# A change to a kernel

A Trainium2 kernel in Tile. Each change is traced through the code before it is run; then its result is given, and at the end why.

## The inputs

From the reference program:

~~~python
D_MODEL = 1024
BATCH = 1
SEQ = 1024
DEPTH = 1
GRID_W = 64
CTX_LEN = 256
D_MIX = D_MODEL
D_CONV = D_MIX // 2
CONV_HEADS = 8
CONV_HEAD_DIM = D_CONV // CONV_HEADS
D_CONV_H = (CONV_HEADS // 2) * CONV_HEAD_DIM
D_SSM = D_MIX - D_CONV
SSM_GROUP = 16
SSM_GROUPS = D_SSM // SSM_GROUP
SSM_STATE = 64
D_IN = 3 * D_CONV + D_SSM
D_FF = 2816
N_MOD = 9
EPS = 1e-6
DT_MIN = 1e-3
DT_MAX = 1e-1
kernel_name = "hymba_style_conv_s5_macaron_dit_block"
_drawn_inputs = setup_inputs
def setup_inputs(seed: int = 0) -> dict:
    key = jax.random.key(seed)
    ks = iter(jax.random.split(key, 40))
    f32 = jnp.float32
    def nrm(shape, scale):
        return scale * jax.random.normal(next(ks), shape, f32)
    def gain(shape):
        return 1.0 + nrm(shape, 0.05)
    L = DEPTH
    G, P, H = SSM_GROUPS, SSM_STATE, SSM_GROUP
    return {
        'x': nrm((BATCH, SEQ, D_MODEL), 1.0),
        'c': nrm((BATCH, D_MODEL), 1.0),
        'ctx': nrm((BATCH, CTX_LEN, D_MODEL), 1.0),
        'c_ctx': nrm((D_MODEL,), 1.0),
        'w_ada': nrm((L, D_MODEL, N_MOD * D_MODEL), 0.5 * D_MODEL ** -0.5),
        'b_ada': nrm((L, N_MOD * D_MODEL), 0.02),
        'ffn1_g_pre': gain((L, D_MODEL)),
        'ffn1_g_post': gain((L, D_MODEL)),
        'ffn1_w_gu': nrm((L, D_MODEL, 2 * D_FF), D_MODEL ** -0.5),
        'ffn1_w_down': nrm((L, D_FF, D_MODEL), D_FF ** -0.5),
        'mix_g_pre': gain((L, D_MODEL)),
        'mix_g_post': gain((L, D_MODEL)),
        'w_in': nrm((L, D_MODEL, D_IN), D_MODEL ** -0.5),
        'conv_w': nrm((L, 3, D_CONV), 3 ** -0.5),
        'ssm_lam_re': -0.5 + nrm((L, 2, G, P), 0.01),
        'ssm_lam_im': math.pi * jnp.arange(P, dtype=f32) + nrm((L, 2, G, P), 0.01),
        'ssm_log_dt': jax.random.uniform(next(ks), (L, 2, G), f32, math.log(DT_MIN), math.log(DT_MAX)),
        'ssm_b_re': nrm((L, 2, G, P, H), H ** -0.5),
        'ssm_b_im': nrm((L, 2, G, P, H), H ** -0.5),
        'ssm_c_re': nrm((L, 2, G, H, P), 0.5),
        'ssm_c_im': nrm((L, 2, G, H, P), 0.5),
        'ssm_d': nrm((L, D_SSM), 0.5),
        'w_glu': nrm((L, D_SSM, D_SSM), D_SSM ** -0.5),
        'b_glu': nrm((L, D_SSM), 0.02),
        'w_out': nrm((L, D_MIX, D_MODEL), D_MIX ** -0.5),
        'ffn2_g_pre': gain((L, D_MODEL)),
        'ffn2_g_post': gain((L, D_MODEL)),
        'ffn2_w_gu': nrm((L, D_MODEL, 2 * D_FF), D_MODEL ** -0.5),
        'ffn2_w_down': nrm((L, D_FF, D_MODEL), D_FF ** -0.5),
    }
def setup_inputs(seed=0):
    import zlib
    import numpy as np
    out = dict(_drawn_inputs(seed))
    spreads = {}
    factors = {'ctx': 173.64,
     'c_ctx': 41.032,
     'ffn1_g_pre': 4.784,
     'ffn1_g_post': 6.721,
     'mix_g_post': 3.53,
     'ssm_lam_re': 200.0,
     'b_glu': 55.137,
     'ffn2_g_pre': 5.712,
     'ffn2_g_post': 7.574,
     'w_glu': 2.683,
     'ssm_lam_im': 3.648,
     'ssm_log_dt': 4.189,
     'ssm_b_re': 4.015,
     'ssm_b_im': 3.853,
     'ssm_c_re': 4.018,
     'ssm_c_im': 4.025}
    for name, (base, spread) in spreads.items():
        noise = np.random.default_rng([zlib.crc32(name.encode()), seed]).standard_normal(out[name].shape)
        drawn = base * np.exp(spread * noise) if base else spread * noise
        out[name] = jnp.asarray(drawn.astype(out[name].dtype))
    for name, factor in factors.items():
        out[name] = (out[name] * factor).astype(out[name].dtype)
    return out
~~~

## The kernel

This version passes the check below. Parts that the changes do not touch are left out, as marked.

~~~python
import math
from contextlib import ExitStack
import concourse.bass as bass
import concourse.tile as tile
from concourse import mybir
from concourse.masks import make_identity
F32 = mybir.dt.float32
F32R = mybir.dt.float32r
I32 = mybir.dt.int32
AF = mybir.ActivationFunctionType
OP = mybir.AluOpType
AX = mybir.AxisListType
P = 128
D = 1024
KT = D // P
DFF = 2816
NF = DFF // P
NT = 1024
NC = 256
EPS = 1e-6
G = 32
PAIRS = G // 2
H = 16
T8 = 8
CL = NT // T8
CC = NC // T8
CS = CC + CL
PI = math.pi
BO, CO, EO, TO = 0, 512, 1024, 1664
PW = 1920
class Kernel:
    def __init__(self, tc, es, ins, out):
        self.tc = tc
        self.nc = tc.nc
        self.es = es
        self.i = ins
        self.out = out
        self.n = 0
        self.fill = None
    def nm(self, base):
        self.n += 1
        return f"{base}_{self.n}"
    def pool(self, name, bufs=1, **kw):
        return self.es.enter_context(self.tc.tile_pool(name=name, bufs=bufs, **kw))
    def t(self, pool, shape, tag, dt=F32, bufs=None):
        kw = {} if bufs is None else {"bufs": bufs}
        return pool.tile(shape, dt, tag=tag, name=self.nm(tag), **kw)
    def ps(self):
        return self.psum.tile([P, 512], F32, tag="ps", name=self.nm("ps"))
    def step(self, n=1):
        for _ in range(n):
            if self.fill is not None:
                try:
                    next(self.fill)
                except StopIteration:
                    self.fill = None
    def drain(self):
        while self.fill is not None:
            self.step()
    def load(self, dst, src):
        self.nc.sync.dma_start(dst, src)
    def tr(self, dst, src, n):
        self.nc.tensor.matmul(dst, src, self.ident[:n, :n], start=True, stop=True)
    def split(self, hi, lo, src):
        self.nc.scalar.activation(hi, src, AF.Copy)
        self.nc.vector.tensor_tensor(lo, src, hi.bitcast(F32), OP.subtract)
    def mul(self, o, a, b, e=None):
        (e or self.nc.vector).tensor_tensor(o, a, b, OP.mult)
    def add(self, o, a, b, e=None):
        (e or self.nc.vector).tensor_tensor(o, a, b, OP.add)
    def sub(self, o, a, b, e=None):
        (e or self.nc.vector).tensor_tensor(o, a, b, OP.subtract)
    def ts(self, o, a, s1, s2=None, op0=OP.mult, op1=OP.add):
        if s2 is None:
            self.nc.vector.tensor_scalar(o, a, s1, None, op0=op0)
        else:
            self.nc.vector.tensor_scalar(o, a, s1, s2, op0=op0, op1=op1)
    def stt(self, o, a, s, b, op0, op1):
        self.nc.vector.scalar_tensor_tensor(o, a, s, b, op0=op0, op1=op1)
    def setup(self):
# ... lines 81 to 83 left out
        self.psum = self.pool("psum", bufs=8, space=bass.MemoryType.PSUM)
        self.sm = self.pool("sm", bufs=8)
        self.wp = self.pool("wp", bufs=2)
        self.tp = self.pool("tp", bufs=6)
        self.hp = self.pool("hp", bufs=16)
        dr = self.dr
        self.x1d = self.t(dr, [T8, CL, D], "x1d")
# ... lines 91 to 95 left out
        self.ud = self.t(dr, [G * H, T8, CL], "ud")
# ... lines 97 to 106 left out
        pt = self.ps()
# ... lines 108 to 121 left out
        pt = self.ps()
# ... lines 123 to 142 left out
        self.modc = {}
    def ada_load(self, mod, kt, pool, tag):
        w = self.t(pool, [P, D], tag)
        self.load(w, self.i["w_ada"][0, kt * P : (kt + 1) * P, mod * D : (mod + 1) * D])
        return w
    def ada_acc(self, acc, w, kt, cond):
        s = self.scol[:, 8 * cond + kt : 8 * cond + kt + 1]
        if kt == 0:
            self.ts(acc, w, s)
        else:
            self.stt(acc, w, s, acc, OP.mult, OP.add)
    def ada_col(self, acc, mod, cond):
        nc = self.nc
        tmp = self.t(self.tp, [P, D], "t")
        nc.vector.transpose(tmp, acc)
        red = self.t(self.sm, [P, 32], "sm")
        nc.vector.tensor_reduce(
            red, tmp.rearrange("p (b j) -> p b j", j=32), axis=AX.X, op=OP.add
        )
        pt = self.ps()
        nc.tensor.matmul(pt[:, :32], self.sel, red, start=True, stop=True)
        col = self.t(self.cp, [P, KT], f"mod{mod}_{cond}")
        for q in range(4):
            r = slice(32 * q, 32 * q + 32)
            self.add(
                col[r, :],
                pt[r, :32].rearrange("p (k q) -> p q k", q=4)[:, q, :],
                self.b_ada(mod)[r, :],
            )
        self.modc[mod, cond] = col
        return col
    def ada_scale(self, mod, cond, k):
        col = self.modc[mod, cond]
        self.stt(col, col, 1.0, self.gpre(k), OP.add, OP.mult)
    def ada_gate(self, mod, cond, k, half, slot):
        col = self.modc[mod, cond]
        self.stt(col, col, 0.5 if half else 1.0, self.gpost(k), OP.mult, OP.mult)
        pt = self.ps()
        self.tr(pt[:KT, :P], col, P)
        row = self.t(self.tp, [KT, P], "t")
        self.nc.vector.tensor_copy(row, pt[:KT, :P])
        self.load(self.rowd[slot][:, :], row)
    def gate_tile(self, slot):
        g = self.t(self.tp, [P, D], "gate", bufs=1)
        self.load(
            g, self.rowd[slot].rearrange("k p -> (k p)").partition_broadcast(P)
        )
        return g
    def ada_mod(self, mod, conds):
        accs = [self.t(self.tp, [P, D], "t") for _ in conds]
        for kt in range(KT):
            w = self.ada_load(mod, kt, self.tp, "t")
            for a, cond in zip(accs, conds):
                self.ada_acc(a, w, kt, cond)
            yield
        for a, cond in zip(accs, conds):
            self.ada_col(a, mod, cond)
        yield
    def rsq(self, ss):
        v = self.t(self.sm, [P, 1], "sv")
        self.ts(v, ss, 1.0 / D, EPS)
        y = self.t(self.sm, [P, 1], "sy")
        yi = self.t(self.sm, [P, 1], "sy", dt=I32)
        self.nc.vector.tensor_scalar(
            yi, v.bitcast(I32), 1, None, op0=OP.logical_shift_right
        )
        self.nc.vector.tensor_scalar(
            y.bitcast(I32), yi, -1.0, 1597463007.0, op0=OP.mult, op1=OP.add
        )
        for _ in range(3):
            q = self.t(self.sm, [P, 1], "sq")
            self.stt(q, y, y, v, OP.mult, OP.mult)
            self.ts(q, q, -0.5, 1.5)
            z = self.t(self.sm, [P, 1], "sy")
            self.mul(z, y, q)
            y = z
        return y
    def sumsq(self, src):
        ss = self.t(self.sm, [P, 1], "ss")
        junk = self.t(self.tp, [P, D], "t2", dt=mybir.dt.bfloat16, bufs=3)
        self.nc.scalar.activation(junk, src, AF.Square, accum_out=ss)
        return ss
    def prenorm(self, xs, a, b, hi, lo):
        nc = self.nc
        n = len(xs)
        dg = self.t(self.tp, [P, n, P], "t2", bufs=3)
        for k, xt in enumerate(xs):
            r = self.rsq(self.sumsq(xt))
            self.ts(dg[:, k, :], self.ident, r)
        for kt in range(KT):
            pt = self.ps()
            for k, xt in enumerate(xs):
                nc.tensor.matmul(
                    pt[:, k * P : (k + 1) * P],
                    xt[:, kt * P : (kt + 1) * P],
                    dg[:, k, :],
                    start=True,
                    stop=True,
                )
            h = self.t(self.tp, [P, 512], "t2", bufs=3)
            h = h[:, : n * P]
            nc.scalar.activation(
                h, pt[:, : n * P], AF.Identity, scale=a[:, kt : kt + 1], bias=b[:, kt : kt + 1]
            )
            nc.vector.tensor_copy(hi(kt), h)
            self.sub(lo(kt), h, hi(kt).bitcast(F32))
    def postnorm(self, y, gate, xsrc):
        r = self.rsq(self.sumsq(y))
        xr = self.t(self.tp, [P, D], "t")
        self.load_block(xr, xsrc)
        self.stt(y, y, r, gate, OP.mult, OP.mult)
        self.add(y, y, xr)
    def load_block(self, dst, src):
        if isinstance(src, list):
            for k, s in enumerate(src):
                self.load(dst[32 * k : 32 * k + 32, :], s)
        else:
            self.load(dst, src)
    def wcols(self, w, c0, alt=None):
        raw = self.t(self.wp, [P, KT, P], "wr", bufs=4)
        self.load(raw, w[:, c0 : c0 + P].rearrange("(k p) n -> p k n", p=P))
        if alt is None:
            hi = self.t(self.wp, [P, KT, P], "wh", dt=F32R)
            lo = self.t(self.wp, [P, KT, P], "wl", dt=F32R)
        else:
            hi = self.t(alt[0], [P, KT, P], alt[1], dt=F32R)
            lo = self.t(alt[0], [P, KT, P], alt[1], dt=F32R)
        self.split(hi, lo, raw)
        return hi, lo
    def wrows(self, w, r0, alt=None):
        raw = self.t(self.wp, [P, D], "wr", bufs=4)
        self.load(raw, w[r0 : r0 + P, :])
        if alt is None:
            hi = self.t(self.wp, [P, D], "wh", dt=F32R)
            lo = self.t(self.wp, [P, D], "wl", dt=F32R)
        else:
            hi = self.t(alt[0], [P, D], alt[1], dt=F32R)
            lo = self.t(alt[0], [P, D], alt[1], dt=F32R)
        self.split(hi, lo, raw)
        return hi, lo
    def proj(self, pt, w, hi, lo, nk=KT):
        nc = self.nc
        for kt in range(nk):
            wh, wl = w[0][:, kt, :], w[1][:, kt, :]
            nc.tensor.matmul(pt, wh, hi(kt), start=kt == 0, stop=False)
            nc.tensor.matmul(pt, wh, lo(kt), start=False, stop=False)
            nc.tensor.matmul(pt, wl, hi(kt), start=False, stop=kt == nk - 1)
    def ffn_g(self, wgu, hi, lo, ntok, sget, fills, alt=None):
        nc = self.nc
        n = min(512, ntok)
        nh = ntok // n
        todo = []
        f = 0
        if alt is not None and nh == 2:
            todo = [(0, 0), (1, 0), (0, 1), (1, 1)]
            f = 2
        todo += [(g, h) for g in range(f, NF) for h in range(nh)]
        ws = {}
        for f, h in todo:
            if f not in ws:
                self.step(fills)
                ws[f] = [
                    self.wcols(wgu, f * P + q * DFF, alt if f == 1 else None) for q in range(2)
                ]
            cs = slice(h * n, (h + 1) * n)
            pg, pu = self.ps(), self.ps()
            self.proj(pg[:, :n], ws[f][0], lambda k: hi(k)[:, cs], lambda k: lo(k)[:, cs])
            self.proj(pu[:, :n], ws[f][1], lambda k: hi(k)[:, cs], lambda k: lo(k)[:, cs])
            sg = self.t(self.tp, [P, 512], "t2", bufs=3)
            nc.scalar.activation(sg[:, :n], pg[:, :n], AF.Silu)
            self.mul(sget(f)[:, cs], sg[:, :n], pu[:, :n])
    def ffn_d(self, wd, sget, t0, ntb, sspool, epilogue, fills=0):
        nc = self.nc
        n = ntb * P
        acc = [[self.ps() for _ in range(2)] for _ in range(ntb)]
        def mm(tb, k, w, ss):
            sh = ss[:, 0, tb * P : (tb + 1) * P]
            sl = ss[:, 1, tb * P : (tb + 1) * P]
            for l, r, st, sp in ((sh, w[0], True, False), (sh, w[1], False, False), (sl, w[0], False, True)):
                for q in range(2):
                    nc.tensor.matmul(
                        acc[tb][q],
                        l,
                        r[:, q * 512 : (q + 1) * 512],
                        start=st and k == 0,
                        stop=sp and k == NF - 1,
                    )
        last = []
        for k in range(NF):
            self.step(fills)
            w = self.wrows(wd, k * P)
            pool, tag = sspool(k)
            ss = self.t(pool, [P, 2, n], tag, dt=F32R)
            self.split(ss[:, 0, :], ss[:, 1, :], sget(k)[:, t0 * P : t0 * P + n])
            if k < NF - 2:
                for tb in range(ntb):
                    mm(tb, k, w, ss)
            else:
                last.append((k, w, ss))
        ys = []
        for tb in range(ntb):
            for k, w, ss in last:
                mm(tb, k, w, ss)
        for tb in range(ntb):
            y = self.t(self.tp, [P, D], "t")
            nc.scalar.activation(y[:, :512], acc[tb][0], AF.Copy)
            nc.vector.tensor_copy(y[:, 512:], acc[tb][1])
            ys.append(y)
            epilogue(t0 + tb, y)
        return ys
# ... lines 353 to 388 left out
    def cmul(self, orr, oi, ar, ai, br, bi, t1, e=None):
        self.mul(orr, ar, br, e)
        self.mul(t1, ai, bi, e)
        self.sub(orr, orr, t1, e)
        self.mul(oi, ar, bi, e)
        self.mul(t1, ai, br, e)
        self.add(oi, oi, t1, e)
    def s5_prep(self, pool, tag):
        nc, i = self.nc, self.i
        pl = nc.gpsimd
        slot = lambda shape: self.t(pool, shape, tag)
        arena = slot([P, D])
        used = [0]
        def A(n):
            v = arena[:, used[0] : used[0] + n]
            used[0] += n
            assert used[0] <= D
            return v
# ... lines 407 to 415 left out
        pt = self.ps()
# ... lines 417 to 444 left out
        for lo, n, m in ((2, 1, 1), (3, 2, 2), (5, 4, 4)):
# ... lines 446 to 514 left out
        ct = slot([P, 2, 32, H])
# ... lines 516 to 588 left out
        self.add(lag0, lag0, kt_[0:16, 1].rearrange("p a n -> p (a n)"))
        for t in range(T8):
            r = slice(t * H, t * H + H)
            if t < 7:
                self.load(self.gd[:, :, 14 - t], kt_[r, 0].rearrange("p a (q k) -> p (a q) k", q=2))
            if t > 0:
                self.load(self.gd[:, :, 7 - t], kt_[r, 1].rearrange("p a (q k) -> p (a q) k", q=2))
        self.load(self.gd[:, :, 7], lag0.rearrange("p (g k) -> p g k", k=H))
        yield
        for t in range(T8):
            r = slice(t * H, t * H + H)
            self.load(self.td[r], self.gd[:, :, 7 - t : 15 - t].rearrange("h g l k -> h g (l k)"))
        yield
        for d in range(2):
            for o in range(2):
                dps = slice(16 * d + 8 * o, 16 * d + 8 * o + 8)
                mr, mi, xt = slot([P, 8, T8, H]), slot([P, 8, T8, H]), slot([P, 8, T8, H])
                if d == 0:
                    pr, pi = pw[:, 0, 1:9, dps], pw[:, 1, 1:9, dps]
                else:
                    pr, pi = pw[:, 0, 8:0:-1, dps], pw[:, 1, 8:0:-1, dps]
                shp = [P, 8, T8, H]
                prb = pr.rearrange("p t a -> p a t").unsqueeze(3).to_broadcast(shp)
                pib = pi.rearrange("p t a -> p a t").unsqueeze(3).to_broadcast(shp)
                cr_ = ct[:, 0, dps, :].unsqueeze(2).to_broadcast(shp)
                ci_ = ct[:, 1, dps, :].unsqueeze(2).to_broadcast(shp)
                self.mul(mr, cr_, prb, pl)
                self.mul(xt, ci_, pib, pl)
                self.add(mr, mr, xt, pl)
                yield
                self.mul(mi, ci_, prb, pl)
                self.mul(xt, cr_, pib, pl)
                self.sub(mi, mi, xt, pl)
                for r, m in ((0, mr), (1, mi)):
                    c0 = CO + 256 * d + 128 * r
                    self.load(pdv[:, 8 * o : 8 * o + 8, c0 : c0 + P], m.rearrange("p a t h -> p a (t h)"))
                yield
        for r in range(2):
            for d in range(2):
                c0 = EO + 320 * d + 160 * r
                self.load(pdv[:, :, c0 : c0 + 32], e32[r][:, 16 * d : 16 * d + 16, :])
        for b in range(8):
            dps = slice(4 * b, 4 * b + 4)
            d, a0 = b // 4, 4 * (b % 4)
            er, ei, xt = slot([P, 4, 4, 32]), slot([P, 4, 4, 32]), slot([P, 4, 4, 32])
            er, ei, xt = er[:], ei[:], xt[:]
            shp = [P, 4, 4, 32]
            x0 = e32[0][:, dps, :].unsqueeze(2).to_broadcast(shp)
            x1 = e32[1][:, dps, :].unsqueeze(2).to_broadcast(shp)
            v0 = v[:, 0, 1:5, dps].rearrange("p m a -> p a m").unsqueeze(3).to_broadcast(shp)
            v1 = v[:, 1, 1:5, dps].rearrange("p m a -> p a m").unsqueeze(3).to_broadcast(shp)
            self.cmul(er, ei, x0, x1, v0, v1, xt, pl)
            for r, m in ((0, er), (1, ei)):
                c0 = EO + 320 * d + 160 * r + 32
                self.load(pdv[:, a0 : a0 + 4, c0 : c0 + P], m.rearrange("p a m n -> p a (m n)"))
            yield
    def u_ctx(self, hi, lo):
        for j in range(4):
            w = self.wcols(self.i["w_in"][0], 1536 + P * j)
            pt = self.ps()
            self.proj(pt[:, :NC], w, hi, lo)
            u = self.t(self.tp, [P, NC], "t2", bufs=3)
            self.nc.scalar.activation(u, pt[:, :NC], AF.Copy)
            self.load(self.ucd[j * P : (j + 1) * P].rearrange("p t c -> p (t c)"), u)
    def u_lat(self, hi, lo, ut):
        win = self.i["w_in"][0]
        for b in range(2):
            ws = [self.wcols(win, 1536 + P * (2 * b + j)) for j in range(2)]
            us = [self.t(self.tp, [P, NT], "t") for _ in range(2)]
            for h in range(2):
                cs = slice(512 * h, 512 * h + 512)
                for j in range(2):
                    pt = self.ps()
                    self.proj(pt, ws[j], lambda k: hi(k)[:, cs], lambda k: lo(k)[:, cs])
                    self.nc.scalar.activation(us[j][:, cs], pt, AF.Copy)
            for j in range(2):
                m = 2 * b + j
                r = slice(m * P, m * P + P)
                self.load(self.ud[r].rearrange("p t c -> p (t c)"), us[j])
                src = self.ud[r].rearrange("(g h) t c -> t h g c", h=H)
                for t in range(T8):
                    self.load(ut[t * H : t * H + H, 8 * m : 8 * m + 8, CC : CC + CL], src[t])
    def s5_pair(self, pool, a, ut, yps):
        nc, pl = self.nc, self.nc.gpsimd
        pt = self.t(pool, [P, PW], "pt", bufs=2)
        self.load(pt[:, :TO], self.pd[a])
        self.load(pt[:, TO:].rearrange("p (q n) -> p q n", q=2), self.td[:, 2 * a : 2 * a + 2, :])
        sv = []
        for d in range(2):
            bt = self.ps()
            bv = bt[:, :320].rearrange("p (r n) -> p r n", r=2)
            for q in range(2):
                g = 2 * a + q
                rhs = ut[:, g, 0:CS] if d == 0 else ut[:, g, CS + CC - 1 : CC - 1 : -1]
                for r in range(2):
                    c0 = BO + 256 * d + 128 * r + 64 * q
                    nc.tensor.matmul(
                        bv[64 * q : 64 * q + 64, r, :], pt[:, c0 : c0 + 64], rhs, start=True, stop=True
                    )
            e0 = EO + 320 * d
            er, ei = pt[:, e0 : e0 + CS], pt[:, e0 + CS : e0 + 2 * CS]
            b2 = lambda v: v.unsqueeze(1).to_broadcast([P, 2, v.shape[1]])
            p1 = self.t(pool, [P, 2, CS], "p1")
            p2 = self.t(pool, [P, 2, CS], "p2")
            z = self.t(pool, [P, 2, CS], "z")
            self.mul(p1, bv, b2(er))
            self.mul(p2, bv, b2(ei))
            self.add(z[:, 0], p1[:, 0], p2[:, 1])
            self.sub(z[:, 1], p1[:, 1], p2[:, 0])
            w = self.t(pool, [P, 2, CS], "w", bufs=2)
            r8 = self.r8[:, 16 * d + a : 16 * d + a + 1].to_broadcast([P, CS])
            for r in range(2):
                nc.vector.tensor_tensor_scan(
                    w[:, r], r8, z[:, r], 0.0, op0=OP.mult, op1=OP.add
                )
            ws = w[:, :, CC - 1 : CS - 1]
            q1 = self.t(pool, [P, 2, CL], "q1")
            q2 = self.t(pool, [P, 2, CL], "q2")
            s = self.t(pool, [P, 2, CL], f"s{d}", bufs=2)
            self.mul(q1, ws, b2(er[:, CC - 1 : CS - 1]), pl)
            self.mul(q2, ws, b2(ei[:, CC - 1 : CS - 1]), pl)
            self.sub(s[:, 0], q1[:, 0], q2[:, 1], pl)
            self.add(s[:, 1], q1[:, 1], q2[:, 0], pl)
            sv.append(s)
        for q in range(2):
            o = yps[q][:, (a % 4) * CL : (a % 4) * CL + CL]
            nc.tensor.matmul(o, pt[:, TO + P * q : TO + P * q + P], ut[:, 2 * a + q, CC : CC + CL], start=True, stop=False)
            rp = slice(64 * q, 64 * q + 64)
            for d in range(2):
                for r in range(2):
                    c0 = CO + 256 * d + 128 * r
                    s = sv[d][rp, r, :] if d == 0 else sv[d][rp, r, ::-1]
                    nc.tensor.matmul(
                        o, pt[rp, c0 : c0 + P], s, start=False, stop=d == 1 and r == 1
                    )
    def s5_out(self, pool, j, yps, zp):
        nc = self.nc
        ye = self.t(pool, [P, 4, 2, CL], "ye")
        for q in range(2):
            nc.scalar.activation(ye[:, :, q, :], yps[q].rearrange("p (a c) -> p a c", c=CL), AF.Copy)
        ydf = self.yd.rearrange("t h g c -> (t h) g c")
        self.load(ydf[:, 8 * j : 8 * j + 8, :], ye.rearrange("p a q c -> p (a q) c"))
        y = self.t(self.tp, [P, NT], "t")
        yv = y.rearrange("p (t c) -> p t c", t=T8)
        for g in range(8):
            self.load(yv[H * g : H * g + H], self.yd[:, :, 8 * j + g, :].rearrange("t h c -> h t c"))
# ... lines 735 to 743 left out
    def conv_proj(self, m, hi, lo):
        w = self.wcols(self.i["w_in"][0], P * m)
        res = []
        for h in range(2):
            cs = slice(512 * h, 512 * h + 512)
            pt = self.ps()
            self.proj(pt, w, lambda k: hi(k)[:, cs], lambda k: lo(k)[:, cs])
            res.append(pt)
        return res
    def conv(self, j, hi, lo, dst):
        nc = self.nc
        pc = self.conv_proj(4 + j, hi, lo)
        cv = self.t(self.tp, [P, NT], "t")
        for h in range(2):
            nc.scalar.activation(cv[:, 512 * h : 512 * h + 512], pc[h], AF.Copy)
        yield
        pv = self.conv_proj(8 + j, hi, lo)
        for h in range(2):
            cs = slice(512 * h, 512 * h + 512)
            self.mul(cv[:, cs], cv[:, cs], pv[h])
        w0, w1, w2 = (self.convw(w, j) for w in range(3))
        o = dst
        nc.scalar.activation(o, cv, AF.Copy, scale=w1)
        if j < 2:
            self.stt(o[:, CL:], cv[:, : NT - CL], w0, o[:, CL:], OP.mult, OP.add)
            self.stt(o[:, : NT - CL], cv[:, CL:], w2, o[:, : NT - CL], OP.mult, OP.add)
            first = lambda v: v[:, 0:CL].rearrange("p (r k) -> p r k", k=8)
            last = lambda v: v[:, NT - CL : NT].rearrange("p (r k) -> p r k", k=8)
            self.stt(first(o)[:, :, 1:], last(cv)[:, :, :7], w0, first(o)[:, :, 1:], OP.mult, OP.add)
            self.stt(last(o)[:, :, :7], first(cv)[:, :, 1:], w2, last(o)[:, :, :7], OP.mult, OP.add)
        else:
            ov = o.rearrange("p (t c) -> p t c", t=T8)
            vv = cv.rearrange("p (t c) -> p t c", t=T8)
            self.stt(ov[:, :, 8:], vv[:, :, : CL - 8], w0, ov[:, :, 8:], OP.mult, OP.add)
            self.stt(ov[:, :, : CL - 8], vv[:, :, 8:], w2, ov[:, :, : CL - 8], OP.mult, OP.add)
        yield
        pb = self.conv_proj(j, hi, lo)
        for h in range(2):
            cs = slice(512 * h, 512 * h + 512)
            self.mul(o[:, cs], o[:, cs], pb[h])
        yield
    def out_half(self, ysrc, w, evac):
        nc = self.nc
        for g in range(4):
            acc = [[self.ps() for _ in range(2)] for _ in range(2)]
            for k in range(4):
                ss = self.t(self.tp, [P, 2, 256], "t2", dt=F32R, bufs=3)
                ysrc(k, ss, slice(256 * g, 256 * g + 256))
                for tb in range(2):
                    sh = ss[:, 0, tb * P : tb * P + P]
                    sl = ss[:, 1, tb * P : tb * P + P]
                    for l, r, st, sp in (
                        (sh, w[k][0], True, False),
                        (sh, w[k][1], False, False),
                        (sl, w[k][0], False, True),
                    ):
                        for q in range(2):
                            nc.tensor.matmul(
                                acc[tb][q], l, r[:, q * 512 : q * 512 + 512],
                                start=st and k == 0, stop=sp and k == 3,
                            )
            for tb in range(2):
                evac(2 * g + tb, acc[tb])
    def run(self):
        nc, i = self.nc, self.i
        self.setup()
        self.r8 = self.t(self.cp, [P, 32], "r8")
        xs = i["x"][0].rearrange("(c t) d -> t c d", t=T8)
        os_ = self.out[0].rearrange("(c t) d -> t c d", t=T8)
        cs = i["ctx"][0].rearrange("(c t) d -> t c d", t=T8)
        cblk = lambda b: [cs[4 * b + k] for k in range(4)]
        with self.tc.tile_pool(name="fp1", bufs=22, reuse_waits="tile") as fp:
            hc = [self.t(self.hp, [P, 4, NC], "h", dt=F32R) for _ in range(4)]
            chi = lambda k: hc[k // 4][:, k % 4, :]
            clo = lambda k: hc[2 + k // 4][:, k % 4, :]
            ct = [self.t(self.tp, [P, D], "t") for _ in range(2)]
            for b in range(2):
                self.load_block(ct[b], cblk(b))
            wt = {m: [self.ada_load(m, k, fp, "s") for k in range(KT)] for m in (1, 0)}
            for cond in (1, 0):
                for m in (1, 0):
                    acc = self.t(self.tp, [P, D], "t")
                    for k in range(KT):
                        self.ada_acc(acc, wt[m][k], k, cond)
                    self.ada_col(acc, m, cond)
                    if m == 1:
                        self.ada_scale(1, cond, 0)
                if cond == 1:
                    self.prenorm(ct, self.modc[1, 1], self.modc[0, 1], chi, clo)
            def fill():
                yield from self.ada_mod(2, (1, 0))
                self.ada_gate(2, 1, 0, True, 0)
                self.ada_gate(2, 0, 0, True, 1)
                yield
                for m in (3, 4):
                    yield from self.ada_mod(m, (1, 0))
                self.ada_scale(4, 1, 1)
                self.ada_scale(4, 0, 1)
                yield from self.s5_prep(fp, "s")
                for m in (5, 6, 7, 8):
                    yield from self.ada_mod(m, (0,))
                self.ada_gate(5, 0, 1, False, 2)
                self.ada_scale(7, 0, 2)
                self.ada_gate(8, 0, 2, True, 3)
            self.fill = fill()
            sc = [self.t(fp, [P, 4, NC], "s") for _ in range(6)]
            sget = lambda f: sc[f // 4][:, f % 4, :]
            self.ffn_g(i["ffn1_w_gu"][0], chi, clo, NC, sget, 2)
            hl = [self.t(self.hp, [P, NT], "h", dt=F32R) for _ in range(16)]
            hi = lambda k: hl[k]
            lo = lambda k: hl[8 + k]
            def load_x(b):
                xt = [self.t(self.tp, [P, D], "t") for _ in range(4)]
                for k in range(4):
                    self.load(xt[k], xs[4 * b + k])
                sl = slice(512 * b, 512 * b + 512)
                self.prenorm(
                    xt, self.modc[1, 0], self.modc[0, 0], lambda k: hi(k)[:, sl], lambda k: lo(k)[:, sl]
                )
            gate = self.gate_tile(0)
            ys = self.ffn_d(
                i["ffn1_w_down"][0], sget, 0, 2, lambda k: (fp, "s"),
                lambda tb, y: self.postnorm(y, gate, cblk(tb)), 1,
            )
            for b in range(2):
                load_x(b)
            hc2 = [self.t(fp, [P, 4, NC], "s", dt=F32R) for _ in range(4)]
            chi2 = lambda k: hc2[k // 4][:, k % 4, :]
            clo2 = lambda k: hc2[2 + k // 4][:, k % 4, :]
            self.prenorm(ys, self.modc[4, 1], self.modc[3, 1], chi2, clo2)
            self.u_ctx(chi2, clo2)
            st = [self.t(fp, [P, NT], "s") for _ in range(NF)]
            self.ffn_g(i["ffn1_w_gu"][0], hi, lo, NT, lambda f: st[f], 6)
            self.drain()
            gate = self.gate_tile(1)
            hm = [self.t(self.hp, [P, NT], "h", dt=F32R) for _ in range(16)]
            mhi = lambda k: hm[k]
            mlo = lambda k: hm[8 + k]
            for b in range(2):
                def epi(tb, y):
                    self.postnorm(y, gate, xs[tb])
                    self.load(self.x1d[tb], y)
                ys = self.ffn_d(
                    i["ffn1_w_down"][0], lambda f: st[f], 4 * b, 4,
                    lambda k: (self.hp, "h") if b == 0 else (self.tp, "t") if k < 2 else (fp, "s"), epi,
                )
                sl = slice(512 * b, 512 * b + 512)
                self.prenorm(
                    ys, self.modc[4, 0], self.modc[3, 0], lambda k: mhi(k)[:, sl], lambda k: mlo(k)[:, sl]
                )
        with self.tc.tile_pool(name="mp", bufs=1, reuse_waits="tile") as mp:
            yc = [self.t(mp, [P, NT], "yc", bufs=4) for _ in range(4)]
            with self.tc.tile_pool(name="sp", bufs=1, reuse_waits="tile") as sp:
                ut = self.t(sp, [P, G, CS + CC], "ut")
                src = self.ucd.rearrange("(g h) t c -> t h g c", h=H)
                for t in range(T8):
                    for c0 in (0, CS):
                        self.load(ut[t * H : t * H + H, :, c0 : c0 + CC], src[t])
                self.u_lat(mhi, mlo, ut)
                z = []
                for j in range(4):
                    yps = [self.ps() for _ in range(2)]
                    cv = self.conv(j, mhi, mlo, yc[j])
                    for a in range(4 * j, 4 * j + 4):
                        self.s5_pair(sp, a, ut, yps)
                        next(cv, None)
                    for _ in cv:
                        pass
                    z.append(self.s5_out(sp, j, yps, (mp, f"z{j}")))
            with self.tc.tile_pool(name="qp", bufs=1, reuse_waits="tile") as qp:
                wo = [self.wrows(i["w_out"][0], k * P, (self.hp, "h")) for k in range(4)]
                part = [self.t(qp, [P, D], f"part{tb}") for tb in range(T8)]
                def csplit(k, ss, sl):
                    self.split(ss[:, 0], ss[:, 1], yc[k][:, sl])
                def cevac(tb, acc):
                    nc.scalar.activation(part[tb][:, :512], acc[0], AF.Copy)
                    nc.vector.tensor_copy(part[tb][:, 512:], acc[1])
                self.out_half(csplit, wo, cevac)
                zs = [[self.t(self.hp, [P, NT], "h", dt=F32R) for _ in range(2)] for _ in range(4)]
                for k in range(4):
                    self.split(zs[k][0], zs[k][1], z[k])
                wg = []
                for b in range(2):
                    raw = self.t(self.wp, [P, 2, 512], "wr", bufs=4)
                    self.load(raw, i["w_glu"][0, 256 * b : 256 * b + 256].rearrange("(k p) n -> p k n", p=P))
                    wh = self.t(self.wp, [P, 2, 512], "wh", dt=F32R)
# ... lines 930 to 932 left out
                wo2 = [
                    self.wrows(i["w_out"][0], (4 + k) * P, (mp, "yc") if k < 2 else (qp, f"wo{k}"))
                    for k in range(4)
                ] if False else []
                for k in range(4):
                    raw = self.t(self.wp, [P, D], "wr", bufs=4)
                    self.load(raw, i["w_out"][0, (4 + k) * P : (5 + k) * P, :])
                    pr = []
                    for r in range(2):
                        if k < 2:
                            pr.append(self.t(mp, [P, D], "yc", dt=F32R, bufs=4))
                        else:
                            pr.append(self.t(qp, [P, D], f"wo{k}{r}", dt=F32R))
                    self.split(pr[0], pr[1], raw)
                    wo2.append(pr)
                for h in range(2):
                    sl = slice(512 * h, 512 * h + 512)
                    ths = []
                    for m in range(4):
                        pt = self.ps()
                        ms = slice(m * P, m * P + P)
                        for k in range(4):
                            wh, wl = wg[k // 2][0][:, k % 2, ms], wg[k // 2][1][:, k % 2, ms]
                            nc.tensor.matmul(pt, wh, zs[k][0][:, sl], start=k == 0, stop=False)
                            nc.tensor.matmul(pt, wh, zs[k][1][:, sl], start=False, stop=False)
                            nc.tensor.matmul(pt, wl, zs[k][0][:, sl], start=False, stop=k == 3)
                        th = self.t(self.tp, [P, 512], "t2", bufs=3)
                        nc.scalar.activation(
                            th, pt, AF.Tanh, scale=0.25, bias=self.hbglu[:, m : m + 1]
                        )
                        self.stt(z[m][:, sl], th, 1.0, z[m][:, sl], OP.add, OP.mult)
                def ssplit(k, ss, sl):
                    nc.scalar.activation(ss[:, 0], z[k][:, sl], AF.Copy, scale=0.25)
                    self.stt(ss[:, 1], z[k][:, sl], 0.25, ss[:, 0].bitcast(F32), OP.mult, OP.subtract)
                gate = self.gate_tile(2)
                hf = [self.t(self.hp, [P, NT], "h", dt=F32R) for _ in range(16)]
                fhi = lambda k: hf[k]
                flo = lambda k: hf[8 + k]
                group = []
                def oevac(tb, acc):
                    y = self.t(self.tp, [P, D], "t")
                    for q in range(2):
# ... lines 975 to 987 left out
        with self.tc.tile_pool(name="fp2", bufs=22, reuse_waits="tile") as fp:
# ... lines 989 to 992 left out
                def epi2(tb, y):
                    self.postnorm(y, gate, self.x2d[tb])
                    self.load(os_[tb], y)
# ... lines 996 to 998 left out
_INS = [
# ... lines 1000 to 1006 left out
def body(tc, *args):
    ins = dict(zip(_INS, args))
    with ExitStack() as es:
        Kernel(tc, es, ins, args[len(_INS)]).run()
def kernel(**inputs):
# ... lines 1012 to 1016 left out
    for name in _INS:
        a = np.ascontiguousarray(inputs[name])
        arrays[f"in_{name}"] = a
        args.append(
            nc.dram_tensor(f"in_{name}", a.shape, mybir.dt.from_np(a.dtype), kind="ExternalInput").ap()
        )
    args.append(nc.dram_tensor("out_0", (1, NT, D), F32, kind="ExternalOutput").ap())
# ... lines 1024 to 1028 left out
~~~

## The check

Each version is built for the chip and then run in the instruction-level simulator with its race detector on. The run must end, and the outputs must be finite and agree with the reference within bounds. A version can fail by a data race, a semaphore race, a deadlock, NaN or inf, wrong values, a read of memory that it has not written, or a refusal by the build. The simulator fills memory that was never written with NaN and refuses most reads of bytes that still belong to an earlier tile. Tile gives a tile its slot at its first write; tiles of one tag take their slots in the order in which the code first writes them, while other ready work may be reordered; a deadlock over slots is found when the kernel is built.

## Change 1, to the kernel above

~~~diff
--- before.py
+++ after.py
@@ -650,24 +650,24 @@
             u = self.t(self.tp, [P, NC], "t2", bufs=3)
             self.nc.scalar.activation(u, pt[:, :NC], AF.Copy)
             self.load(self.ucd[j * P : (j + 1) * P].rearrange("p t c -> p (t c)"), u)
-    def u_lat(self, hi, lo, ut):
+    def u_lat(self, hi, lo, b):
         win = self.i["w_in"][0]
-        for b in range(2):
-            ws = [self.wcols(win, 1536 + P * (2 * b + j)) for j in range(2)]
-            us = [self.t(self.tp, [P, NT], "t") for _ in range(2)]
-            for h in range(2):
-                cs = slice(512 * h, 512 * h + 512)
-                for j in range(2):
-                    pt = self.ps()
-                    self.proj(pt, ws[j], lambda k: hi(k)[:, cs], lambda k: lo(k)[:, cs])
-                    self.nc.scalar.activation(us[j][:, cs], pt, AF.Copy)
+        ws = [self.wcols(win, 1536 + P * (2 * b + j)) for j in range(2)]
+        us = [self.t(self.tp, [P, NT], "t") for _ in range(2)]
+        for h in range(2):
+            cs = slice(512 * h, 512 * h + 512)
             for j in range(2):
-                m = 2 * b + j
-                r = slice(m * P, m * P + P)
-                self.load(self.ud[r].rearrange("p t c -> p (t c)"), us[j])
-                src = self.ud[r].rearrange("(g h) t c -> t h g c", h=H)
-                for t in range(T8):
-                    self.load(ut[t * H : t * H + H, 8 * m : 8 * m + 8, CC : CC + CL], src[t])
+                pt = self.ps()
+                self.proj(pt, ws[j], lambda k: hi(k)[:, cs], lambda k: lo(k)[:, cs])
+                self.nc.scalar.activation(us[j][:, cs], pt, AF.Copy)
+        for j in range(2):
+            m = 2 * b + j
+            self.load(self.ud[m * P : m * P + P].rearrange("p t c -> p (t c)"), us[j])
+    def u_read(self, ut):
+        for m in range(4):
+            src = self.ud[m * P : m * P + P].rearrange("(g h) t c -> t h g c", h=H)
+            for t in range(T8):
+                self.load(ut[t * H : t * H + H, 8 * m : 8 * m + 8, CC : CC + CL], src[t])
     def s5_pair(self, pool, a, ut, yps):
         nc, pl = self.nc, self.nc.gpsimd
         pt = self.t(pool, [P, PW], "pt", bufs=2)
@@ -813,84 +813,95 @@
         cs = i["ctx"][0].rearrange("(c t) d -> t c d", t=T8)
         cblk = lambda b: [cs[4 * b + k] for k in range(4)]
         with self.tc.tile_pool(name="fp1", bufs=22, reuse_waits="tile") as fp:
-            hc = [self.t(self.hp, [P, 4, NC], "h", dt=F32R) for _ in range(4)]
-            chi = lambda k: hc[k // 4][:, k % 4, :]
-            clo = lambda k: hc[2 + k // 4][:, k % 4, :]
-            ct = [self.t(self.tp, [P, D], "t") for _ in range(2)]
+            hl = [self.t(self.hp, [P, NT], "h", dt=F32R) for _ in range(16)]
+            hi = lambda k: hl[k]
+            lo = lambda k: hl[8 + k]
+            xt = [self.t(self.tp, [P, D], "t") for _ in range(4)]
+            for k in range(4):
+                self.load(xt[k], xs[k])
+            wt = {m: [self.ada_load(m, k, fp, "s") for k in range(KT)] for m in (1, 0)}
+            for m in (1, 0):
+                acc = self.t(self.tp, [P, D], "t")
+                for k in range(KT):
+                    self.ada_acc(acc, wt[m][k], k, 0)
+                self.ada_col(acc, m, 0)
+            self.ada_scale(1, 0, 0)
             for b in range(2):
-                self.load_block(ct[b], cblk(b))
-            wt = {m: [self.ada_load(m, k, fp, "s") for k in range(KT)] for m in (1, 0)}
-            for cond in (1, 0):
+                if b:
+                    xt = [self.t(self.tp, [P, D], "t") for _ in range(4)]
+                    for k in range(4):
+                        self.load(xt[k], xs[4 * b + k])
+                sl = slice(512 * b, 512 * b + 512)
+                self.prenorm(
+                    xt, self.modc[1, 0], self.modc[0, 0], lambda k: hi(k)[:, sl], lambda k: lo(k)[:, sl]
+                )
+            def fill():
                 for m in (1, 0):
                     acc = self.t(self.tp, [P, D], "t")
                     for k in range(KT):
-                        self.ada_acc(acc, wt[m][k], k, cond)
-                    self.ada_col(acc, m, cond)
-                    if m == 1:
-                        self.ada_scale(1, cond, 0)
-                if cond == 1:
-                    self.prenorm(ct, self.modc[1, 1], self.modc[0, 1], chi, clo)
-            def fill():
-                yield from self.ada_mod(2, (1, 0))
+                        self.ada_acc(acc, wt[m][k], k, 1)
+                    self.ada_col(acc, m, 1)
+                    yield
+                self.ada_scale(1, 1, 0)
+                for m in (2, 3, 4):
+                    yield from self.ada_mod(m, (1, 0))
                 self.ada_gate(2, 1, 0, True, 0)
                 self.ada_gate(2, 0, 0, True, 1)
-                yield
-                for m in (3, 4):
-                    yield from self.ada_mod(m, (1, 0))
                 self.ada_scale(4, 1, 1)
                 self.ada_scale(4, 0, 1)
-                yield from self.s5_prep(fp, "s")
                 for m in (5, 6, 7, 8):
                     yield from self.ada_mod(m, (0,))
                 self.ada_gate(5, 0, 1, False, 2)
                 self.ada_scale(7, 0, 2)
                 self.ada_gate(8, 0, 2, True, 3)
             self.fill = fill()
+            st = [self.t(fp, [P, NT], "s") for _ in range(NF)]
+            self.ffn_g(i["ffn1_w_gu"][0], hi, lo, NT, lambda f: st[f], 4)
+            self.drain()
+            gate = self.gate_tile(1)
+            hm = [self.t(self.hp, [P, NT], "h", dt=F32R) for _ in range(16)]
+            mhi = lambda k: hm[k]
+            mlo = lambda k: hm[8 + k]
+            hc = [self.t(fp, [P, 4, NC], "s", dt=F32R) for _ in range(4)]
+            chi = lambda k: hc[k // 4][:, k % 4, :]
+            clo = lambda k: hc[2 + k // 4][:, k % 4, :]
+            def ctx_in():
+                for _ in range(6):
+                    yield
+                ct = [self.t(fp, [P, D], "s") for _ in range(2)]
+                for b in range(2):
+                    self.load_block(ct[b], cblk(b))
+                self.prenorm(ct, self.modc[1, 1], self.modc[0, 1], chi, clo)
+            for b in range(2):
+                def epi(tb, y):
+                    self.postnorm(y, gate, xs[tb])
+                    self.load(self.x1d[tb], y)
+                if b:
+                    self.fill = ctx_in()
+                ys = self.ffn_d(
+                    i["ffn1_w_down"][0], lambda f: st[f], 4 * b, 4,
+                    lambda k: (self.hp, "h") if b == 0 else (self.tp, "t") if k < 2 else (fp, "s"), epi, b,
+                )
+                sl = slice(512 * b, 512 * b + 512)
+                self.prenorm(
+                    ys, self.modc[4, 0], self.modc[3, 0], lambda k: mhi(k)[:, sl], lambda k: mlo(k)[:, sl]
+                )
+            self.fill = self.s5_prep(fp, "s")
             sc = [self.t(fp, [P, 4, NC], "s") for _ in range(6)]
             sget = lambda f: sc[f // 4][:, f % 4, :]
             self.ffn_g(i["ffn1_w_gu"][0], chi, clo, NC, sget, 2)
-            hl = [self.t(self.hp, [P, NT], "h", dt=F32R) for _ in range(16)]
-            hi = lambda k: hl[k]
-            lo = lambda k: hl[8 + k]
-            def load_x(b):
-                xt = [self.t(self.tp, [P, D], "t") for _ in range(4)]
-                for k in range(4):
-                    self.load(xt[k], xs[4 * b + k])
-                sl = slice(512 * b, 512 * b + 512)
-                self.prenorm(
-                    xt, self.modc[1, 0], self.modc[0, 0], lambda k: hi(k)[:, sl], lambda k: lo(k)[:, sl]
-                )
+            self.drain()
             gate = self.gate_tile(0)
             ys = self.ffn_d(
                 i["ffn1_w_down"][0], sget, 0, 2, lambda k: (fp, "s"),
                 lambda tb, y: self.postnorm(y, gate, cblk(tb)), 1,
             )
-            for b in range(2):
-                load_x(b)
             hc2 = [self.t(fp, [P, 4, NC], "s", dt=F32R) for _ in range(4)]
             chi2 = lambda k: hc2[k // 4][:, k % 4, :]
             clo2 = lambda k: hc2[2 + k // 4][:, k % 4, :]
             self.prenorm(ys, self.modc[4, 1], self.modc[3, 1], chi2, clo2)
+            self.u_lat(mhi, mlo, 0)
             self.u_ctx(chi2, clo2)
-            st = [self.t(fp, [P, NT], "s") for _ in range(NF)]
-            self.ffn_g(i["ffn1_w_gu"][0], hi, lo, NT, lambda f: st[f], 6)
-            self.drain()
-            gate = self.gate_tile(1)
-            hm = [self.t(self.hp, [P, NT], "h", dt=F32R) for _ in range(16)]
-            mhi = lambda k: hm[k]
-            mlo = lambda k: hm[8 + k]
-            for b in range(2):
-                def epi(tb, y):
-                    self.postnorm(y, gate, xs[tb])
-                    self.load(self.x1d[tb], y)
-                ys = self.ffn_d(
-                    i["ffn1_w_down"][0], lambda f: st[f], 4 * b, 4,
-                    lambda k: (self.hp, "h") if b == 0 else (self.tp, "t") if k < 2 else (fp, "s"), epi,
-                )
-                sl = slice(512 * b, 512 * b + 512)
-                self.prenorm(
-                    ys, self.modc[4, 0], self.modc[3, 0], lambda k: mhi(k)[:, sl], lambda k: mlo(k)[:, sl]
-                )
         with self.tc.tile_pool(name="mp", bufs=1, reuse_waits="tile") as mp:
             yc = [self.t(mp, [P, NT], "yc", bufs=4) for _ in range(4)]
             with self.tc.tile_pool(name="sp", bufs=1, reuse_waits="tile") as sp:
@@ -899,7 +910,8 @@
                 for t in range(T8):
                     for c0 in (0, CS):
                         self.load(ut[t * H : t * H + H, :, c0 : c0 + CC], src[t])
-                self.u_lat(mhi, mlo, ut)
+                self.u_lat(mhi, mlo, 1)
+                self.u_read(ut)
                 z = []
                 for j in range(4):
                     yps = [self.ps() for _ in range(2)]
~~~

### Trace

1. The diff, hunk by hunk.
   - `u_lat(self, hi, lo, b)` now handles one half. It uses tags "wr", "wh", "wl", "t" and "ps", and writes `self.ud` in DRAM.
   - `u_read(ut)` is new. It reads all of `self.ud` into `ut[..., CC : CC + CL]`.
   - The start of `run` now fills 16 `hl` tiles ("h") from `xs`, using condition 0, with `xt` in "t" (4 tiles) and `wt` in "s" (16 tiles).
   - `fill()` now opens with condition 1 for modulations 1 and 0, then runs mods 2 to 8. `s5_prep` is taken out of it.
   - The latent `ffn_g` moves ahead, with 22 `st` tiles in "s" and `fills` 4.
   - `ctx_in` is new: six yields, then `ct` (2 tiles in "s"), then `prenorm` into `hc` (4 tiles in "s").
   - The latent `ffn_d` gets `fills` = `b`, so the second half steps `ctx_in`.
   - The context FFN follows, with `s5_prep` as its fill, then a drain, the context down projection, `u_lat(mhi, mlo, 0)` and `u_ctx`.
   - In the mixer, `u_lat(mhi, mlo, 1)` and `u_read(ut)` replace the single call.

2. Start, tag "t" (6 slots). `xt` takes 4, the first `acc` one, and the `tmp` in `ada_col` one. The second `acc` is a seventh tile. Does it have to wait for `xt[0]`, which `prenorm` reads only after both modulations? Slots come from a free pool: in the unchanged `ada_mod`, two accumulators stay live while eight `w` tiles pass through the other four slots. The first `acc` is free after `nc.vector.transpose(tmp, acc)`, so the seventh tile takes that slot. No cycle here.

3. `wt` against `st`, tag "s" (22 slots). `wt` holds 16 slots and the fill still reads it. `st[0]` to `st[5]` fit beside it, and `st[6]` needs a `wt` tile released. With `fills` 4, the step before f = 0 runs trips 1 to 4 of the fill: m = 1, m = 0, and after `ada_scale(1, 1, 0)` the first two trips of `ada_mod(2, ...)`. Every read of `wt` therefore precedes `st[0]` in the code and depends on nothing in the FFN, so the 16 slots come free.

4. Number of fill trips. The condition 1 part gives 2 yields, mods 2 to 4 give 3 × 9 = 27, and mods 5 to 8 give 36, for 65 in all. `ffn_g` offers 22 × 4 = 88 steps, and `self.drain()` follows. `gate_tile(1)` reads `rowd[1]` after `ada_gate(2, 0, 0, True, 1)` has been issued, and `modc[4, 0]` and `modc[3, 0]` exist before the latent prenorm. The names are in order.

5. Latent `ffn_d`, b = 0. `fills` is 0, so nothing is stepped. `acc = [[self.ps() for _ in range(2)] for _ in range(ntb)]` with `ntb` = 4 makes 8 tiles. The pool is `self.pool("psum", bufs=8, ...)`, and each [P, 512] fp32 tile is 2 KiB, one bank. The Trainium skill's PSUM page gives 8 banks of 2 KiB per partition, so this call owns all of PSUM from the first matmuls until its epilogues. Nothing inside the b = 0 loop asks for another "ps" tile, and `prenorm(ys, ...)` comes after all the epilogue copies out of `acc`. This half goes through.

6. Latent `ffn_d`, b = 1, with `self.fill = ctx_in()` and one step per k.
   - k = 0: the step stops at yield 1. `mm` for tb = 0 to 3 writes all 8 accumulators with `start=st and k == 0`, so all 8 banks are taken.
   - k = 1 to 5: the steps stop at yields 2 to 6. The accumulators stay open.
   - k = 6: the seventh step passes the loop of six yields, loads `ct`, and calls `self.prenorm(ct, ..., chi, clo)` to its end, because `prenorm` has no yield.
   - k = 21, the last: `stop=sp and k == NF - 1` would close the groups. Only after that do `nc.scalar.activation(y[:, :512], acc[tb][0], AF.Copy)` and `tensor_copy` read the banks and let them go.

7. Where does the `prenorm` called at k = 6 get its bank? For each kt it does `pt = self.ps()` and then writes it by `nc.tensor.matmul(pt[:, k * P : (k + 1) * P], ...)`. All eight slots of "ps" belong to `acc`. The first `pt` therefore waits for the release of some `acc[tb][q]`, which needs the matmuls of k = 6 to 21 and the epilogue copy.

8. Can the scheduler move those matmuls ahead of the waiting `prenorm`? They are other work, so reordering is conceivable, and their inputs decide it. For b = 1 the lambda gives `(self.tp, "t") if k < 2 else (fp, "s")`, so `ss` for k = 6 is a tile of "s", first written by `self.split(...)`. In code order the "s" tiles first written around here are: `ss` for k = 2 to 5, the two `ct`, then `hc[0]`, `hc[2]`, `hc[1]`, `hc[3]` through `hi(kt)` and `lo(kt)`, then `ss` for k = 6. Tiles of one tag are first written in that order, so `ss` for k = 6 cannot get its slot before `hc` has been written.

9. What do the `hc` writes need? `nc.vector.tensor_copy(hi(kt), h)` reads `h`, which `nc.scalar.activation(h, pt[:, : n * P], ...)` makes from `pt`. The cycle is: `pt` waits for a bank of `acc`; `acc` waits for the matmuls of k = 6 onward; those wait for `ss` of k = 6; that waits for the first writes of `hc`; and those wait for `pt`. No link depends on timing.

10. Slot space in "s" at the same point, in case it offers a way out. At k = 6, `st[6]` to `st[21]` hold 16 slots, `ct` 2, and the four slots of `ss` 2 to 5 become free when their matmuls finish. There is room for `hc`, 16 + 2 + 4 = 22, so the missing resource is the PSUM bank and spare "s" slots would not supply it. In the earlier code `ffn_d` with fills ran only with `ntb` = 2, four banks, leaving four for the filling work; the halves with `ntb` = 4 had no fill.

11. Remaining places. In the context FFN, `s5_prep` is drained before `gate_tile(0)`; its middle is partly left out, so its slot use beside six `sc` tiles cannot be totalled here. `u_lat(..., 0)` writes rows 0 to 255 of `ud` and `u_lat(..., 1)` rows 256 to 511, and `u_read` covers m = 0 to 3 afterwards in the code, so each row has a writer before its read and Tile tracks the dependency.

12. Weighing. The cycle of step 9 is found while slots are assigned, before any instruction runs, and it holds on every schedule that respects first-write order within a tag. No earlier place refuses the build. The forecast is a deadlock over the PSUM slots, closed through the order of tag "s", reported when the kernel is built.

Verdict before the run: it deadlocks (chance of passing: 3 in 100).

### Result

The version deadlocked.

~~~text
DeadlockException: Deadlock detected!
Tile gate_1392_7858 (needed by I-7859, InstDMACopy from kernel.py::61) is waiting for a slot of tag 'gate' of pool 'tp' (bufs=1); all of that tag's slots are held by gate_608_3580.
Tile ps_895_4904 (needed by I-4905, InstMatmult from kernel.py::235) is waiting for a slot of tag 'ps' of pool 'psum' (bufs=8); all of that tag's slots are held by ps_838_4637, ps_839_4638, ps_840_4639, ps_841_4640, ps_842_4641, ps_843_4642, ps_844_4643, ps_845_4644.
Tile wh_920_5028 (needed by I-5030, InstActivation from kernel.py::65) is waiting for a slot of tag 'wh' of pool 'wp' (bufs=2); all of that tag's slots are held by wh_912_4962, wh_916_4995.
Tile wr_935_5158 (needed by I-5159, InstDMACopy from kernel.py::61) is waiting for a slot of tag 'wr' of pool 'wp' (bufs=4); all of that tag's slots are held by wr_919_5026, wr_923_5059, wr_927_5092, wr_931_5125.
If the tiles on a line above must be live at the same time, raise bufs= for their tag or give some of them another tag.
  line 1036, in kernel: with tile.TileContext(nc) as tc:
~~~

## Trying a fix

Steps 6 to 9 found this: `ps_895_4904` is the context `prenorm` bank, and `ps_838_4637` to `ps_845_4644` are the eight accumulators. The repair keeps that `prenorm` outside the latent `ffn_d`, after its copies; before b = 1, all 22 "s" slots hold `st`.

~~~diff
--- before.py
+++ after.py
@@ -866,11 +866,10 @@
             chi = lambda k: hc[k // 4][:, k % 4, :]
             clo = lambda k: hc[2 + k // 4][:, k % 4, :]
+            ct = [self.t(fp, [P, D], "s") for _ in range(2)]
             def ctx_in():
                 for _ in range(6):
                     yield
-                ct = [self.t(fp, [P, D], "s") for _ in range(2)]
                 for b in range(2):
                     self.load_block(ct[b], cblk(b))
-                self.prenorm(ct, self.modc[1, 1], self.modc[0, 1], chi, clo)
             for b in range(2):
                 def epi(tb, y):
@@ -887,4 +886,5 @@
                     ys, self.modc[4, 0], self.modc[3, 0], lambda k: mhi(k)[:, sl], lambda k: mlo(k)[:, sl]
                 )
+            self.prenorm(ct, self.modc[1, 1], self.modc[0, 1], chi, clo)
             self.fill = self.s5_prep(fp, "s")
             sc = [self.t(fp, [P, 4, NC], "s") for _ in range(6)]
~~~

The seventh step now only loads `ct`, so nothing inside the latent down projection asks for a ninth bank, and `hc` is written after the `ss` tiles. At k = 6, sixteen `st` and two `ct` leave four "s" slots for `ss`, which recycle. The risk is the context FFN: four `hc` and six `sc` leave twelve slots for `s5_prep`, whose middle is left out. Its printed tail likely fits, so a pass is more likely than not. Chance of passing: 73 in 100.

The patched version passed the check.

The pass confirms that keeping the context `prenorm` out of the latent `ffn_d` removes the deadlock, and that `s5_prep`, whose middle the forecast guessed at, finds its "s" slots. The patched version was not run on a chip. The patch cures the fault. The early load of `ct` stays; what is given up is stepping `prenorm` beside the second half's matmuls. Both hunks were tested together, so neither is proven alone.

## Why change 1 failed

A filler may ask for a PSUM tile only while the loop around it leaves a bank free, or can finish before the filler's tiles are written. By the rule given under the check, tiles of one tag are first written in code order, which puts the later `ss` behind `hc`. Before the change the latent `ffn_d` was called without fills, and its default `fills=0` kept every filler out.

On a chip. The build stops while the instructions are being ordered, so no program exists and nothing reaches a chip.

The trace in hindsight. The forecast was right. Steps 6 to 9 decided it: eight accumulators open, a `prenorm` traced at k = 6, then the circle through "ps". The failing run confirms the PSUM holders; the "s" link of steps 8 and 9 rests on the first-write rule and is not printed in the message. Step 3's and step 10's slot counts recount correctly. Step 11 left the `s5_prep` total open because of left-out lines; the patched version shows that it fits beside `hc` and `sc`, though not by what margin.

To carry over. When a filler generator is stepped inside a loop that holds accumulators open, add its PSUM tiles to those held, and check whether the loop's later tiles share a tag with the filler's outputs and so must be first written after them.
